# A change to a kernel

A Trainium2 kernel in raw Bass. Each change is traced through the code before it is run; then its result is given, and at the end why.

## The inputs

From the reference program:

~~~python
D_MODEL = 2048
BATCH = 1
SEQ = 256
DEPTH = 1
CHUNK = 64
D_MIX = D_MODEL
D_LRU = D_MIX // 2
D_POOL = D_MIX - D_LRU
LRU_HEADS = 16
LRU_HEAD_DIM = D_LRU // LRU_HEADS
CONV_WIDTH = 4
LRU_C = 8.0
POOL_WINDOWS = (2, 4, 8, 16)
POOL_GROUPS = len(POOL_WINDOWS)
POOL_GROUP_DIM = D_POOL // POOL_GROUPS
D_FF = ((8 * D_MODEL + 3 * 256 - 1) // (3 * 256)) * 256
N_MOD = 6
EPS = 1e-6
RET_HEADS = 4
RET_HEAD_DIM = 256
RET_WIDTH = RET_HEADS * RET_HEAD_DIM
RET_CHUNK = 128
RET_ROPE_THETA = 10000.0
MOBA_HEADS = 8
MOBA_HEAD_DIM = 128
MOBA_WIDTH = MOBA_HEADS * MOBA_HEAD_DIM
MOBA_BLOCK = 256
MOBA_TOPK = 3
MOBA_Q_CHUNK = 64
ROPE_THETA = 500000.0
ROT_DIM = MOBA_HEAD_DIM // 4
D_FF_2 = 5632
CONV_WIDTH_2 = 3
IN_SIZES = (RET_WIDTH, RET_WIDTH, RET_WIDTH, RET_WIDTH,
            MOBA_WIDTH, MOBA_WIDTH, MOBA_WIDTH,
            D_MODEL, D_MODEL)
IN_TOTAL = sum(IN_SIZES)
_drawn_inputs = setup_inputs
def setup_inputs(seed=0):
    out = dict(first_inputs(seed))
    for name, value in second_inputs(seed + 1).items():
        if name != "x":
            out[name + "_2"] = value
    return out
def setup_inputs(seed=0):
    import zlib
    import numpy as np
    out = dict(_drawn_inputs(seed))
    spreads = {}
    factors = {'g_norm_mix': 3.073,
     'b_conv': 3.804,
     'b_rg_a': 8.0,
     'b_rg_i': 8.0,
     'g_norm_ffn': 3.075,
     'ret_norm_w_2': 3.356,
     'conv_b_2': 8.0}
    for name, (base, spread) in spreads.items():
        noise = np.random.default_rng([zlib.crc32(name.encode()), seed]).standard_normal(out[name].shape)
        drawn = base * np.exp(spread * noise) if base else spread * noise
        out[name] = __import__('jax').numpy.asarray(drawn.astype(out[name].dtype))
    for name, factor in factors.items():
        out[name] = (out[name] * factor).astype(out[name].dtype)
    return out
~~~

## The kernel

This version passes the check below. Parts that the changes do not touch are left out, as marked.

~~~python
from contextlib import ExitStack
import concourse.bass as bass
import concourse.mybir as mybir
import numpy as np
F32 = mybir.dt.float32
F32R = mybir.dt.float32r
ACT = mybir.ActivationFunctionType
ALU = mybir.AluOpType
AX = mybir.AxisListType
P = 128
T = 256
D = 2048
DB = D // P
SLAB = 256
CHUNKS = 4
KT = DB // CHUNKS
RAW = 8
RING = 4
EPS = 1e-6
D_LRU = D // 2
LRU_HEAD = 64
LB = D_LRU // P
# ... lines 23 to 27 left out
N_MOD = 6
# ... lines 29 to 34 left out
IN_SLABS = (2 * D_LRU + D_LRU) // SLAB
OUT_SLABS = D // SLAB
IN2_SLABS = (4 * 1024 + 3 * 1024 + 2 * D) // SLAB
ADA_COLS = 1024
ADA_PARTS = N_MOD * D // ADA_COLS
ADA_FIRST = ADA_PARTS - 1
# ... lines 41 to 58 stand in the diff
IN2_ORDER = [*range(16, 28), *range(0, 16), *range(28, 44)]
V_SLABS = [*range(8, 12), *range(20, 24)]
# ... lines 61 to 83 left out
def build(nc, dram, out):
    ctx = ExitStack()
    def at(name, shape, offset, dt=F32):
        return nc.alloc_sbuf_tensor_at(name, shape, dt, offset=offset)
    top = 16512
    def place(size):
        nonlocal top
        where, top = top, top + size
        return where
    raw = at("raw", [P, RAW, KT, SLAB], place(RAW * KT * SLAB * 4))
    split = at("split", [P, RING, KT, 2, SLAB], place(RING * KT * 2 * SLAB * 4), F32R)
    H_AT = place(DB * 2 * T * 4)
    h_s = at("h_s", [P, DB, 2, T], H_AT, F32R)
    MID = place(DB * 2 * T * 4)
    x_t = at("x_t", [P, DB, T], place(DB * T * 4))
    low = at("low", [P, 2, 2, T], place(2 * 2 * T * 4))
    val_at = place(2 * 2 * T * 4)
    val = at("val", [P, 2, 2, T], val_at)
    val4 = at("val4", [P, 4, T], val_at)
    par = at("par", [P, N_PARAMS], place(N_PARAMS * 4))
    mod = at("mod", [P, N_MOD * DB], place(N_MOD * DB * 4))
# ... lines 105 to 110 stand in the diff
    lam_q = at("lam_q", [P, LB], place(32))
# ... lines 112 to 114 left out
    inv_n = at("inv_n", [P, 16], place(64))
# ... lines 116 to 121 left out
    RSTD = place(1024)
    rstd = at("rstd", [P, T], RSTD)
    F = place(0)
# ... lines 125 to 131 left out
    o_r = at("o_r", [P, LB, 2, T], MID, F32R)
# ... lines 133 to 149 stand in the diff
    o_m = at("o_m", [P, MOBA_HEADS, 2, T], F, F32R)
# ... lines 151 to 168 left out
    def col(name, k=0, n=1):
        a = PARAMS[name][0] + k
        return par[:, a:a + n]
    ps = ctx.enter_context(nc.psum_tensor("ps", [P, 2, 2, 512], F32))
# ... lines 173 to 178 stand in the diff
    hi_ready = sem("hi_ready")
# ... lines 180 to 182 left out
    evacuated = sem("evacuated")
    params_loaded = sem("params_loaded")
# ... lines 185 to 187 left out
    ident_loaded = sem("ident_loaded")
# ... lines 189 to 194 stand in the diff
    mod_ready = sem("mod_ready")
# ... lines 196 to 205 left out
    norm_t = sem("norm_t")
    norm_hi = sem("norm_hi")
    h_ready = sem("h_ready")
# ... lines 209 to 256 left out
    S_IN = 0
    S_OUT = S_IN + IN_SLABS
    S_FFN = S_OUT + OUT_SLABS
    FFN_SPAN = sum(2 * n + OUT_SLABS for n in FFN_GROUPS)
    S_IN2 = S_FFN + FFN_SPAN
    S_MERGE = S_IN2 + IN2_SLABS
# ... lines 263 to 266 left out
        S, pairs = first, 0
# ... lines 268 to 279 left out
    def _(sp):
        sp.dma_start(par[:, :], dram["params"]).then_inc(params_loaded, 16)
        def load(pair, c, src, kt=KT):
            if not (isinstance(pair, int) and pair == 0):
                sp.wait_ge(lo_ready, 2 * CHUNKS * pair + c - RAW + 1)
            sp.dma_start(raw[:, c, 0:kt, :].rearrange("p k n -> p (k n)"), src).then_inc(raw_loaded[c], 16)
# ... lines 286 to 288 left out
        def load_ada(slot, n, i):
            part = ADA_ORDER[n]
            rows = slice(2 * i * P, 2 * i * P + 2 * P)
            src = dram["w_ada"][rows, part * ADA_COLS:(part + 1) * ADA_COLS] if part < ADA_FIRST else \
                dram["w_ada_late"][rows, part - ADA_FIRST]
            sp.dma_start(ada_slot(slot), src.rearrange("(k p) n -> p k n", p=P)).then_inc(ada_loaded[slot], 16)
        for piece in range(EARLY * PIECES):
# ... lines 296 to 309 stand in the diff
            elif S < S_FFN:
                src = dram["w_out"][S - S_OUT, c]
# ... lines 312 to 335 left out
        for j in range(4):
            sp.wait_ge(out_ready, j + 1)
            sp.dma_start(out.rearrange("(b p) t -> p b t", p=P)[:, 4 * j:4 * j + 4, :], out_t[:, 4 * j:4 * j + 4, :])\
              .then_inc(stored, 16)
        sp.wait_ge(stored, 64)
# ... lines 341 to 362 stand in the diff
                    .then_inc(side_loaded, 16)
        pool.wait_ge(chunk_used, CHUNKS * S_FFN)
        pool.dma_start(rope_r[:, :, :], dram["rope_r"]).then_inc(tables_loaded, 16)
        pool.dma_start(rope_m[:, :, :], dram["rope_m"]).then_inc(tables_loaded, 16)
# ... lines 367 to 370 left out
    def _(pe):
        def slab(S, s, acts, kt=KT, guard=None, tok=False, rides=False, after=None):
# ... lines 373 to 382 left out
        def multiply(G, slot, s, acts, k0, kt, first, last, tok=False):
            pe.wait_ge(lo_ready, G + 1)
            for k in range(kt):
                start, stop = first and k == 0, last and k == kt - 1
                for b in range(2):
# ... lines 388 to 392 left out
                    else:
                        pe.matmul(ps[:, s, b, :], split[:, slot, k, 0, b * P:(b + 1) * P],
                                  acts[:, k0 + k, :, :].rearrange("p h t -> p (h t)"), start=start, stop=False)
# ... lines 396 to 434 stand in the diff
            if n == 2:
                pe.wait_ge(gf_added, OUT_SLABS)
                pe.matmul(pm[1][:, T:2 * T], ones[:, :], ssq_gf[:, 0, :], start=True, stop=False)
                pe.matmul(pm[1][:, T:2 * T], ones[:, :], ssq_gf[:, 1, :], start=False, stop=True)
            pe.matmul(pm[1][:, 0:T], ones[:, :], ssq[:, 0, :], start=True, stop=False)
            pe.matmul(pm[1][:, 0:T], ones[:, :], ssq[:, 1, :], start=False, stop=True).then_inc(ssq_summed, 1)
        def normed(k, n=None):
            def guard(c):
                if n is not None and c == 2:
# ... lines 444 to 458 stand in the diff
                pe.wait_ge(side_loaded, 16 * 5)
# ... lines 460 to 466 left out
        def pool_product(g):
            pe.wait_ge(pooled, g + 1)
            if g == 0:
                pe.wait_ge(gates_read, 4)
            else:
                pe.wait_ge(pool_ready, g)
# ... lines 473 to 491 stand in the diff
                if g == 0:
# ... lines 493 to 591 left out
        pe.wait_ge(ret_ready, RET_HEADS)
# ... lines 593 to 602 stand in the diff
            slab(S_OUT2 + q, q, h_s, guard=merged if q == 0 else None)
# ... lines 604 to 606 left out
        ffn(S_FFN2, 3, 4, mid_s, h_s, n_in=3)
    @block.scalar
    def _(act):
        def convert(pair, s, c, kt=KT):
            G = 2 * CHUNKS * pair + CHUNKS * s + c
            act.wait_ge(raw_loaded[CHUNKS * s + c], 16 * (pair + 1))
            if not (isinstance(pair, int) and G < RING):
                act.wait_ge(chunk_used, G - RING + 1)
            act.activation(split[:, c, 0:kt, 0, :], raw[:, CHUNKS * s + c, 0:kt, :], ACT.Copy).then_inc(hi_ready, 1)
        def copy_low(E, s, used):
            act.wait_ge(chunk_used, used)
# ... lines 618 to 624 stand in the diff
                    convert(pair, 1, c, kt_next)
                else:
                    convert(pair + 1, 0, c, kt_next)
                if mid is not None:
                    mid(c)
            S = 2 * pair + s
            copy_low(S + offset[0], s, CHUNKS * S + CHUNKS)
        def last_turn(pair, s):
            S = 2 * pair + s
            copy_low(S + offset[0], s, CHUNKS * S + CHUNKS)
        def copy_row(n):
# ... lines 636 to 645 stand in the diff
            if pre is not None:
                k_h, dst, gains = pre
                for b in range(2 * j, 2 * j + 2):
                    act.activation(dst[:, b, 0, :], x_t[:, b, :], ACT.Copy, scale=gains[:, b:b + 1]).then_inc(norm_hi, 1)
# ... lines 650 to 655 left out
        def root(n):
            act.wait_ge(var_ready, n + 1)
            if n == 2:
                act.activation(rstd_h[:, :], rstd_h[:, :], ACT.Sqrt)
# ... lines 660 to 674 stand in the diff
                act.wait_ge(ssq_added, j - 1)
            act.activation(val[:, j % 2, :, :], x_t[:, 2 * j:2 * j + 2, :], ACT.Square).then_inc(squared, 1)
        root(0)
        act.wait_ge(lam_abs, 1)
        act.activation(lam_e[:, :], lam_p[:, :], ACT.Exp, scale=-1.0).then_inc(lam_exp, 1)
        copy_row(0)
# ... lines 681 to 693 stand in the diff
                blk = 2 * q + b
                act.activation(gate_r[:, blk, :], pm[b][:, 0:T], ACT.Sigmoid, bias=col("b_rg_a", blk))
                last = act.activation(gate_i[:, blk, :], pm[b][:, T:2 * T], ACT.Sigmoid, bias=col("b_rg_i", blk))
            last.then_inc(gates_read, 1)
        def lru_decay(half):
# ... lines 699 to 704 left out
            for blk in range(4 * half, 4 * half + 4):
                last = act.activation(gate_r[:, blk, :], gate_r[:, blk, :], ACT.Exp, scale=lam_8[:, blk:blk + 1])
# ... lines 707 to 731 stand in the diff
            act.activation(mid_s[:, LB + 2 * j:LB + 2 * j + 2, 0, :], xc[:, 2 * j:2 * j + 2, :], ACT.Copy).then_inc(y_hi, 1)
        def pool_high(g):
            act.wait_ge(pool_mm, g + 1)
            if g == 1:
                act.wait_ge(mult_sq, 2)
            for b in range(2):
                ins = act.activation(mid_s[:, 2 * g + b, 0, :], pm[0][:, b * T:(b + 1) * T], ACT.Copy,
# ... lines 739 to 752 stand in the diff
        def ffn(first, n_sq, pre=None):
            for g, gu, n, down, kt, pairs in groups(first):
                def hidden_pair(i, kt_next=KT, mid=None):
# ... lines 756 to 762 stand in the diff
                            act.activation(conv_o[:, 0, :, :], conv_o[:, 0, :, :], ACT.Silu).then_inc(act_done, 1)
# ... lines 764 to 767 left out
                done = 0
# ... lines 769 to 775 stand in the diff
                with act.Fori(done, n - 1) as i:
# ... lines 777 to 785 left out
                        def mid(c):
                            if c == 0 and q >= 1:
                                square(n_sq, q - 1, pre)
# ... lines 789 to 838 left out
        for q in range(IN2_SLABS):
            turn((S_IN2 + q) // 2, q % 2, mid=second_mid(q))
            if 24 <= q < 28:
                act.wait_ge(qkv_stored, q + 1)
                act.activation(g_r[:, 2 * (q - 24):2 * (q - 24) + 2, :], g_r[:, 2 * (q - 24):2 * (q - 24) + 2, :],
                               ACT.Silu).then_inc(act_done, 1)
# ... lines 845 to 851 stand in the diff
            for c in range(CHUNKS):
                if s == 0:
                    convert(pair, 1, c)
# ... lines 855 to 865 stand in the diff
        square(3, OUT_SLABS - 1, pre_2)
# ... lines 867 to 869 left out
    def _(dve):
        steps = Steps()
        def own(ins):
            ins.then_inc(dve_step, 1)
            dve.wait_ge(dve_step, steps.next())
        def convert(pair, s, c, kt=KT):
            G = 2 * CHUNKS * pair + CHUNKS * s + c
# ... lines 877 to 886 stand in the diff
                if scale == "columns":
                    for b in range(2):
                        ins = dve.tensor_scalar(dst[:, b, :], both[:, b, :], rstd_col[:, b:b + 1], None, ALU.mult)
                else:
# ... lines 891 to 897 stand in the diff
                    convert(pair, 1, c, kt_next)
                else:
                    convert(pair + 1, 0, c, kt_next)
                if mid is not None:
                    mid(c)
            evacuate(2 * pair + s + offset[0], s, dst, scale)
        def finish_ada(n):
# ... lines 905 to 915 stand in the diff
            if j == 0:
# ... lines 917 to 928 left out
        def inverse(n):
            dve.wait_ge(std_ready, n + 1)
            own(dve.reciprocal(rstd[:, :], rstd[:, :]))
# ... lines 932 to 952 stand in the diff
                xs = x_t[:, 2 * k + b, :]
                if gate is None:
                    ins = dve.tensor_tensor(xs, xs, dst_val[:, b, :], ALU.add)
                else:
                    ins = dve.scalar_tensor_tensor(out=xs, in0=dst_val[:, b, :],
# ... lines 958 to 965 stand in the diff
        inv_rms(0)
# ... lines 967 to 978 left out
        own(dve.scalar_tensor_tensor(out=lam_p[:, :], in0=lam_p[:, :], scalar=1.0, in1=lam_z[:, :],
                                     op0=ALU.add, op1=ALU.mult))
        own(dve.tensor_scalar(lam_e[:, :], lam, 0.0, None, ALU.min))
        own(dve.scalar_tensor_tensor(out=lam_z[:, :], in0=lam_p[:, :], scalar=-2.0, in1=lam_e[:, :],
                                     op0=ALU.mult, op1=ALU.add))
        own(dve.tensor_scalar(lam_8[:, :], lam_z[:, :], LRU_C, None, ALU.mult))
        dve.tensor_scalar(lam_n8[:, :], lam_z[:, :], -LRU_C, None, ALU.mult).then_inc(lam_ready, 1)
        def modulated_gain(scale, name, first, n):
# ... lines 987 to 1006 stand in the diff
                for b in range(2):
# ... lines 1008 to 1018 left out
        def multiplier(half):
            r = slice(4 * half, 4 * half + 4)
            buf = a_sq[:, :, :]
            dve.wait_ge(decays, half + 1)
            own(dve.tensor_tensor(buf, gate_r[:, r, :], gate_r[:, r, :], ALU.mult))
            dve.scalar_tensor_tensor(out=lru_t[:, r, :].rearrange("p b t -> p (b t)"), in0=buf.rearrange("p b t -> p (b t)"),
                                     scalar=1.0, in1=lru_t[:, r, :].rearrange("p b t -> p (b t)"),
                                     op0=ALU.add, op1=ALU.mult).then_inc(mult_sq, 1)
        def input_gate(half):
            r = slice(4 * half, 4 * half + 4)
            own(dve.tensor_tensor(gate_i[:, r, :], gate_i[:, r, :], xc[:, r, :], ALU.mult))
# ... lines 1030 to 1041 left out
        def y_low(j):
            dve.wait_ge(y_hi, j + 1)
            dve.tensor_tensor(mid_s[:, LB + 2 * j:LB + 2 * j + 2, 1, :], xc[:, 2 * j:2 * j + 2, :],
                              mid_s[:, LB + 2 * j:LB + 2 * j + 2, 0, :].bitcast(F32), ALU.subtract).then_inc(y_ready, 1)
# ... lines 1046 to 1064 stand in the diff
            dve.wait_ge(pool_hi, g + 1)
            for b in range(2):
                ins = dve.scalar_tensor_tensor(out=mid_s[:, 2 * g + b, 1, :], in0=pm[0][:, b * T:(b + 1) * T],
                                               scalar=col("ls_pool", 2 * g + b), in1=mid_s[:, 2 * g + b, 0, :].bitcast(F32),
                                               op0=ALU.mult, op1=ALU.subtract)
# ... lines 1070 to 1103 stand in the diff
            for b in range(2 * j, 2 * j + 2):
                dve.wait_ge(norm_hi, DB * k_h + b + 1)
                dve.scalar_tensor_tensor(out=dst[:, b, 1, :], in0=x_t[:, b, :], scalar=gains[:, b:b + 1],
                                         in1=dst[:, b, 0, :].bitcast(F32), op0=ALU.mult, op1=ALU.subtract).then_inc(h_ready, 1)
# ... lines 1108 to 1117 left out
        def residual_turn(S, k, gate, n_norm, pair, s, kt_next=KT, mid=None, last=False, pre=None):
# ... lines 1119 to 1149 left out
        def out_mid(q):
# ... lines 1151 to 1157 stand in the diff
            residual_turn(S_OUT + q, q, 2, 1, (S_OUT + q) // 2, q % 2, mid=out_mid(q))
        dve.wait_ge(mod_ready, 10)
# ... lines 1160 to 1179 left out
        def ffn(first, n_sq, gate, mid_s=mid_s, pre=None):
            scale = rstd if first == S_FFN2 else None
            for g, gu, n, down, kt, pairs in groups(first):
# ... lines 1183 to 1204 left out
                if first == S_FFN and g == 0:
# ... lines 1206 to 1212 stand in the diff
                        if c == 2:
                            variance(3)
                        if c == 3:
                            inverse(3)
# ... lines 1217 to 1245 left out
        ffn(S_FFN, 2, 5, pre=(2, h_s, gain))
# ... lines 1247 to 1366 left out
        for m in range(OUT_SLABS):
            pair, s = (S_MERGE + m) // 2, m % 2
            for c in range(CHUNKS):
# ... lines 1370 to 1373 left out
                if c == 1:
                    if m == 0:
# ... lines 1376 to 1390 stand in the diff
            residual_turn(S_OUT2 + q, q, None, 3, (S_OUT2 + q) // 2, q % 2, pre=(3, mid_s, col("ffn_norm_w_2", 0, DB)))
# ... lines 1392 to 1446 left out
        at = 0
# ... lines 1448 to 1456 left out
    dram = {k[3:]: nc.dram_tensor(k, v.shape, F32, kind="ExternalInput").ap() for k, v in arrays.items()}
# ... lines 1458 to 1461 left out
~~~

## The check

Each version is built for the chip and then run in the instruction-level simulator with its race detector on. The run must end, and the outputs must be finite and agree with the reference within bounds. A version can fail by a data race, a semaphore race, a deadlock, NaN or inf, wrong values, a read of memory that it has not written, or a refusal by the build. The simulator fills memory that was never written with NaN and refuses most reads of bytes that still belong to an earlier tile.

## Change 1, to the kernel above

~~~diff
--- before.py
+++ after.py
@@ -41,18 +41,24 @@
 RIDE_PARTS = range(ADA_FIRST, ADA_PARTS)
 ADA_ORDER = (2, 0, 3, 1, 4, 5, 8, 6, 9, 7, 10, 11)
 PIECES = DB // 2
-EARLY = 4
-EARLY_RING = 5
-LATE_RING = 3
+EARLY = 2
+EARLY_RING = 4
+LATE_RING = 2
+HALF_SLABS = 8
+HALF_CHUNKS = 2 * HALF_SLABS
+LATE_PIECES = (ADA_PARTS - 4) * PIECES
+FILL_BEFORE, FILL_AFTER = 2, 4
+def _early(G):
+    half, r = divmod(G, HALF_CHUNKS)
+    return r // 2, 2 * half + r % 2
 def _rides():
-    at = []
-    for n in range(EARLY, ADA_PARTS):
-        if n < 10:
-            at += [12 * (n - EARLY) + d for d in (0, 1, 2, 4, 5, 6, 8, 9)]
-        else:
-            at += [CHUNKS * 20 + 20 * (n - 10) + 2 * d for d in range(PIECES)]
+    at = list(range(HALF_CHUNKS))
+    at += [HALF_CHUNKS + r + r // 4 for r in range(6 * PIECES)]
+    at += [CHUNKS * 20 - 1] * (FILL_BEFORE + FILL_AFTER)
+    at += [CHUNKS * 20 + 2 + 2 * r for r in range(2 * PIECES - FILL_BEFORE - FILL_AFTER)]
     return at
 RIDE_AT = _rides()
+FILLERS = range(8 * PIECES + FILL_BEFORE, 8 * PIECES + FILL_BEFORE + FILL_AFTER)
 LAST_RIDE = {n: RIDE_AT[PIECES * (n - EARLY) + PIECES - 1] for n in range(EARLY, ADA_PARTS)}
 RIDE_SLABS = (LAST_RIDE[ADA_PARTS - 1] + 3) // CHUNKS + 1
 IN_ORDER = [*range(0, 4), *range(8, 12), *range(4, 8)]
@@ -105,6 +111,7 @@
     ident = at("ident", [P, P], place(P * 4))
     ones = at("ones", [P, P], place(P * 4))
     gain = at("gain", [P, DB], place(DB * 4))
+    c_act = at("c_act", [P, DB], place(DB * 4))
     sel = at("sel", [P, 2], place(32))
     lam_e = at("lam_e", [P, LB], place(32))
     lam_z = at("lam_z", [P, LB], place(32))
@@ -133,17 +140,16 @@
     v_r = at("v_r", [P, 2, 1024], MID + 16384)
     g_r = at("g_r", [P, LB, T], MID + 24576)
     sig_m = at("sig_m", [P, DB, T], MID + 16384)
+    WPAD = 16
     ride = at("ride", [P, LATE_RING, 2, ADA_COLS], F)
     ride_2 = at("ride_2", [P, EARLY_RING - LATE_RING, 2, ADA_COLS], MID + 16384)
-    row = at("row", [P, 512], F + 24576)
-    c_pad = at("c_pad", [P, DB, 32], F + 26624)
+    pool_x = at("pool_x", [P, 4, 2, WPAD + T], F + 16384)
+    row = at("row", [P, 512], F + 25088)
     w_pool = at("w_pool_sb", [P, 4, 2, 256], MID + 8192)
     PAD = CONV - 1
     xr_pad = at("xr_pad", [P, LB, PAD + T], F + 28672)
     lru_t = at("lru_t", [P, LB, T], F + 28672)
     xc = at("xc", [P, LB, T], F + 36960)
-    WPAD = 16
-    pool_x = at("pool_x", [P, 2, WPAD + T], F + 45152)
     pool_a = at("pool_a", [P, 2, WPAD + T], F + 45152 + 2176)
     pool_b = at("pool_b", [P, 2, WPAD + T], SSQ)
     qk_m = at("qk_m", [P, MOBA_HEADS, 2, T], F)
@@ -173,6 +179,16 @@
     pm = [ctx.enter_context(nc.psum_tensor(f"pm{k}", [P, 512], F32)) for k in range(4)]
     def ada_slot(slot):
         return ride[:, slot, :, :] if slot < LATE_RING else ride_2[:, slot - LATE_RING, :, :]
+    def ada_place(piece):
+        first_late = 4 * PIECES
+        if piece < first_late:
+            return piece % EARLY_RING, piece // EARLY_RING + 1, piece - EARLY_RING + 1
+        slot, turn = (piece - first_late) % LATE_RING, (piece - first_late) // LATE_RING
+        before = first_late // EARLY_RING
+        last = piece - LATE_RING if turn else first_late - EARLY_RING + slot
+        return slot, before + turn + 1, last + 1
+    def scaled(k, b):
+        return xc[:, b - LB, :] if k == 0 and b >= LB else val4[:, b % 4, :]
     def sem(name):
         return ctx.enter_context(nc.semaphore(name))
     raw_loaded = [sem(f"raw_loaded{k}") for k in range(RAW)]
@@ -189,6 +205,7 @@
     constants = sem("constants")
     ada_loaded = [sem(f"ada_loaded{k}") for k in range(EARLY_RING)]
     c_ready = sem("c_ready")
+    rows_ready = sem("rows_ready")
     ada_multiplied = sem("ada_multiplied")
     row_copied = sem("row_copied")
     ada_turned = sem("ada_turned")
@@ -296,14 +313,21 @@
             if piece >= EARLY_RING:
                 sp.wait_ge(ada_multiplied, piece - EARLY_RING + 1)
             load_ada(piece % EARLY_RING, piece // PIECES, piece % PIECES)
-        for c in range(2 * CHUNKS):
-            load(0, c, dram["w_in"][c // CHUNKS, c % CHUNKS])
+        for G in range(RAW):
+            slab, c = _early(G)
+            load(0, G, dram["w_in"][slab, c])
         done_pairs = -(-(RIDE_SLABS * CHUNKS + RAW) // (2 * CHUNKS))
         for G in range(RAW, done_pairs * 2 * CHUNKS):
             for r, at in enumerate(RIDE_AT):
                 if at == G - RAW:
-                    sp.wait_ge(ada_multiplied, EARLY * PIECES + max(r - LATE_RING + 1, 0))
-                    load_ada(r % LATE_RING, EARLY + r // PIECES, r % PIECES)
+                    piece = EARLY * PIECES + r
+                    slot, _, free = ada_place(piece)
+                    sp.wait_ge(ada_multiplied, free)
+                    load_ada(slot, piece // PIECES, piece % PIECES)
+            if G < 2 * HALF_CHUNKS:
+                slab, c = _early(G)
+                load(G // (2 * CHUNKS), G % (2 * CHUNKS), dram["w_in"][slab, c])
+                continue
             S, c = G // CHUNKS, G % CHUNKS
             if S < S_OUT:
                 src = dram["w_in"][S, c]
@@ -341,22 +365,16 @@
     @block.gpsimd
     def _(pool):
         pool.memset(ones[:, :], 1.0).then_inc(constants, 1)
-        pool.memset(sel[:, :], 0.0).then_inc(constants, 1)
-        pool.memset(c_pad[:, :, :], 0.0).then_inc(constants, 1)
-        for h in range(2):
-            pool.wait_ge(constants, 3 + h)
-            pool.memset(sel[64 * h:64 * h + 64, h:h + 1], 1.0).then_inc(constants, 1)
-        pool.wait_ge(constants, 5)
         pool.memset(rg_a[:, :, :], 0.0).then_inc(constants, 1)
         pool.memset(rg_i[:, :, :], 0.0).then_inc(constants, 1)
         pool.memset(xr_pad[:, :, 0:PAD], 0.0).then_inc(constants, 1)
-        pool.memset(pool_x[:, :, 0:WPAD], 0.0).then_inc(constants, 1)
+        pool.memset(pool_x[:, :, :, 0:WPAD], 0.0).then_inc(constants, 1)
         pool.memset(pool_a[:, :, 0:WPAD], 0.0).then_inc(constants, 1)
         for n in range(16):
             pool.memset(inv_n[:, n:n + 1], 1.0 / (n + 1)).then_inc(constants, 1)
         pool.dma_start(ident[:, :], dram["ident"]).then_inc(ident_loaded, 16)
         pool.dma_start(w_pool[:, :, :, :], dram["w_pool"].rearrange("g (k p) n -> p g k n", p=P)).then_inc(side_loaded, 16)
-        pool.wait_ge(constants, 7)
+        pool.wait_ge(constants, 3)
         for w, sb in ((dram["w_rg_a"], rg_a), (dram["w_rg_i"], rg_i)):
             for k in range(2):
                 pool.dma_start(sb[64 * k:64 * k + 64, :, 64 * k:64 * k + 64], w[k].rearrange("h i j -> i h j"))\
@@ -396,39 +414,39 @@
                         mm = pe.matmul(ps[:, s, b, 0:T], split[:, slot, k, 1, b * P:(b + 1) * P],
                                        acts[:, k0 + k, 0, :], start=False, stop=stop)
             mm.then_inc(chunk_used, 1)
-        offset = [0]
+        offset = [HALF_SLABS]
         def evac_count_of(S):
             return S + offset[0]
-        def multiply_ada(n, i, slot, times):
-            if i == 0 and n > 0:
-                pe.wait_ge(row_copied, n)
+        def multiply_ada(piece):
+            n, i = piece // PIECES, piece % PIECES
+            slot, times, _ = ada_place(piece)
+            if i == 0 and n >= 2:
+                pe.wait_ge(mod_ready, n - 1)
             pe.wait_ge(ada_loaded[slot], 16 * times)
-            piece = ada_slot(slot)
+            src = ada_slot(slot)
             for e in range(2):
+                k = 2 * i + e
                 for h in range(2):
                     g = 32 * (2 * h + e)
                     if ADA_ORDER[n] < ADA_FIRST:
-                        moving = piece[:, e, 512 * h:512 * h + 512]
+                        moving = src[:, e, 512 * h:512 * h + 512]
                     else:
-                        moving = piece[:, e, :].rearrange("q (p j) -> q j p", j=8)[:, 4 * h:4 * h + 4, :]
-                    mm = pe.matmul(pm[2][g:g + 32, :], c_pad[:, 2 * i + e, :], moving,
+                        moving = src[:, e, :].rearrange("q (p j) -> q j p", j=8)[:, 4 * h:4 * h + 4, :]
+                    mm = pe.matmul(pm[2 + n % 2][g:g + 1, :], c_act[:, k:k + 1], moving,
                                    start=(i == 0), stop=(i == PIECES - 1))
             mm.then_inc(ada_multiplied, 1)
         def turn_ada(n):
             pe.wait_ge(row_copied, n + 1)
-            if n >= 1:
-                pe.wait_ge(mod_ready, n)
             for j in range(4):
-                mm = pe.matmul(pm[3][:, 2 * j:2 * j + 2], row[:, j * P:(j + 1) * P], sel[:, :], start=True, stop=True)
+                mm = pe.matmul(pm[2 + n % 2][:, 2 * j:2 * j + 2], row[:, j * P:(j + 1) * P], sel[:, :],
+                               start=True, stop=True)
             mm.then_inc(ada_turned, 1)
         def ride_along(G):
             for r, at in enumerate(RIDE_AT):
-                if at == G:
-                    slot = r % LATE_RING
-                    before = len(range(slot, EARLY * PIECES, EARLY_RING))
-                    multiply_ada(EARLY + r // PIECES, r % PIECES, slot, before + r // LATE_RING + 1)
+                if at == G and EARLY * PIECES + r not in FILLERS:
+                    multiply_ada(EARLY * PIECES + r)
             for n, at in LAST_RIDE.items():
-                if at + 2 == G:
+                if at + 2 == G and n != 3:
                     turn_ada(n)
         def sum_squares(n):
             pe.wait_ge(ssq_added, OUT_SLABS * (n + 1))
@@ -444,15 +462,15 @@
                     sum_squares(n)
                 pe.wait_ge(h_ready, DB * k + KT * (c + 1))
             return guard
-        pe.wait_ge(constants, 5)
+        pe.wait_ge(constants, 1)
         pe.wait_ge(c_ready, 1)
-        for n in range(EARLY):
-            for i in range(PIECES):
-                piece = n * PIECES + i
-                multiply_ada(n, i, piece % EARLY_RING, piece // EARLY_RING + 1)
-                if (n, i) == (0, 4):
-                    sum_squares(0)
-            turn_ada(n)
+        pe.wait_ge(rows_ready, 7)
+        for piece in range(EARLY * PIECES):
+            multiply_ada(piece)
+            if piece == 4:
+                sum_squares(0)
+            if piece % PIECES == PIECES - 1:
+                turn_ada(piece // PIECES)
         def gates(q):
             pe.wait_ge(conv_ready, q + 1)
             if q == 0:
@@ -473,19 +491,38 @@
             for b in range(2):
                 for k in range(2):
                     mm = pe.matmul(pm[0][:, b * T:(b + 1) * T], w_pool[:, g, k, b * P:(b + 1) * P],
-                                   val[:, g % 2, k, :], start=(k == 0), stop=(k == 1))
+                                   pool_x[:, g, k, WPAD:], start=(k == 0), stop=(k == 1))
             mm.then_inc(pool_mm, 1)
+        def half_slab(E, after=None):
+            if E >= 2:
+                pe.wait_ge(evacuated, E - 1)
+            for c in range(2):
+                k0 = KT * (2 * (E // HALF_SLABS) + c)
+                if E % HALF_SLABS == 0:
+                    pe.wait_ge(h_ready, k0 + KT)
+                multiply(2 * E + c, (2 * E + c) % RING, E % 2, h_s, k0, KT, c == 0, c == 1)
+                ride_along(2 * E + c)
+        for E in range(HALF_SLABS):
+            half_slab(E)
+        turn_ada(3)
         for q in range(IN_SLABS):
-            slab(S_IN + q, q % 2, h_s, guard=normed(0) if q == 0 else None, rides=True)
+            if q < HALF_SLABS:
+                half_slab(HALF_SLABS + q)
+            else:
+                slab(S_IN + q, q % 2, h_s, rides=True)
             if 1 <= q <= 4:
                 gates(q - 1)
-            if 5 <= q <= 8:
-                pool_product(q - 5)
+            if q == 6:
+                pool_product(0)
+            if 8 <= q <= 10:
+                pool_product(q - 7)
         def mixed(c):
             pe.wait_ge(pool_ready if c < 2 else y_ready, 2 * (c % 2 + 1))
         for q in range(OUT_SLABS):
             slab(S_OUT + q, q % 2, mid_s, guard=mixed if q == 0 else None, rides=True)
         sum_squares(1)
+        for piece in FILLERS:
+            multiply_ada(piece)
         def ffn(first, k_h, n_sq, h_s, mid_s, n_in=None):
             for g, gu, n, down, kt, pairs in groups(first):
                 done = 0
@@ -593,10 +630,10 @@
         pe.wait_ge(moba_ready, MOBA_HEADS)
         with pe.Fori(0, OUT_SLABS) as m:
             for s, acts in ((0, o_r), (1, o_m)):
-                pe.wait_ge(evacuated, m * 2 + S_MERGE + s - 1)
+                pe.wait_ge(evacuated, m * 2 + HALF_SLABS + S_MERGE + s - 1)
                 for c in range(2):
                     multiply(m * CHUNKS + CHUNKS * S_MERGE + 2 * s + c, 2 * s + c, s, acts, c * KT, KT, c == 0, c == 1)
-        offset[0] = OUT_SLABS
+        offset[0] = HALF_SLABS + OUT_SLABS
         def merged(c):
             pe.wait_ge(merged_ready, 2 * (c + 1))
         for q in range(2):
@@ -618,7 +655,7 @@
             if not (isinstance(E, int) and E < 2):
                 act.wait_ge(evacuated, E - 1)
             act.activation(low[:, s, :, :], ps[:, s, :, T:2 * T], ACT.Copy).then_inc(low_copied, 1)
-        offset = [0]
+        offset = [HALF_SLABS]
         def turn(pair, s, mid=None, kt_next=KT):
             for c in range(CHUNKS):
                 if s == 0:
@@ -636,10 +673,10 @@
             act.wait_ge(ada_multiplied, PIECES * (n + 1))
             if n >= 1:
                 act.wait_ge(ada_turned, n)
-            act.activation(row[:, :], pm[2][:, :], ACT.Copy).then_inc(row_copied, 1)
-        def copy_rides(S, c):
+            act.activation(row[:, :], pm[2 + n % 2][:, :], ACT.Copy).then_inc(row_copied, 1)
+        def copy_rides(G):
             for n, at in LAST_RIDE.items():
-                if at + 1 == CHUNKS * S + c:
+                if at + 1 == G and n != 3:
                     copy_row(n)
         def square(n, j, pre=None):
             act.wait_ge(x_updated, OUT_SLABS * (n - 1) + j + 1)
@@ -660,15 +697,14 @@
             act.activation(rstd[:, :], rstd[:, :], ACT.Sqrt).then_inc(std_ready, 1)
         def norm_block(k, shift, b):
             act.wait_ge(norm_t, DB * k + b + 1)
-            act.activation(h_s[:, b, 0, :], val4[:, b % 4, :], ACT.Identity,
+            act.activation(h_s[:, b, 0, :], scaled(k, b), ACT.Identity,
                            bias=mod[:, shift * DB + b:shift * DB + b + 1]).then_inc(norm_hi, 1)
         def norm(n, k, shift):
             root(n)
             for b in range(DB):
                 norm_block(k, shift, b)
         act.wait_ge(params_loaded, 16)
-        act.wait_ge(constants, 3)
-        act.activation(c_pad[:, :, 0], col("c", 0, DB), ACT.Silu).then_inc(c_ready, 1)
+        act.activation(c_act[:, :], col("c", 0, DB), ACT.Silu).then_inc(c_ready, 1)
         act.wait_ge(x_loaded, 16)
         for j in range(OUT_SLABS):
             if j >= 2:
@@ -681,13 +717,25 @@
         copy_row(1)
         for b in range(LB):
             norm_block(0, 0, b)
-        copy_row(2)
-        convert(0, 0, 0)
-        copy_row(3)
+            if b in (3, 5, 7):
+                convert(0, 0, (b - 3) // 2)
+        convert(0, 0, 3)
+        def half_turn(E, mid=None):
+            for c in range(2):
+                G = 2 * E + c
+                ahead = G + RING
+                convert(ahead // (2 * CHUNKS), ahead // CHUNKS % 2, ahead % CHUNKS)
+                copy_rides(G)
+                if mid is not None:
+                    mid(c)
+            if E == HALF_SLABS - 1:
+                copy_row(3)
+            copy_low(E, E % 2, 2 * E + 2)
+        for E in range(HALF_SLABS):
+            half_turn(E)
+        act.wait_ge(mod_ready, 4)
         for b in range(LB, DB):
             norm_block(0, 0, b)
-            if b in (8, 11, 14):
-                convert(0, 0, (b - 5) // 3)
         def sigmoids(q):
             act.wait_ge(gates_mm, q + 1)
             for b in range(2):
@@ -707,25 +755,26 @@
             last.then_inc(decays, 1)
         def first_mid(q):
             def mid(c):
-                copy_rides(S_IN + q, c)
+                if q >= HALF_SLABS:
+                    copy_rides(CHUNKS * (S_IN + q) + c)
                 if c == 0 and 2 <= q <= 5:
                     sigmoids(q - 2)
-                if c == 2 and q in (5, 6):
-                    lru_decay(q - 5)
-                if c == 0 and q in (7, 8):
-                    half = q - 7
+                if c == 1 and q in (6, 7):
+                    lru_decay(q - 6)
+                if c == 0 and q in (8, 9):
+                    half = q - 8
                     act.wait_ge(mult_sq, half + 1)
                     act.activation(lru_t[:, 4 * half:4 * half + 4, :], lru_t[:, 4 * half:4 * half + 4, :], ACT.Sqrt)\
                        .then_inc(mult_ready, 1)
-                if c == 1 and 6 <= q <= 9:
-                    pool_high(q - 6)
+                if c == 1 and q in (7, 9, 10, 11):
+                    pool_high((7, 9, 10, 11).index(q))
                 if c == 0 and q >= 9:
                     gelu(q - 9)
                 if c == 2 and q >= 9:
                     y_high(q - 9)
             return mid
         def gelu(j):
-            act.wait_ge(evacuated, 8 + j + 1)
+            act.wait_ge(evacuated, HALF_SLABS + 8 + j + 1)
             act.activation(val[:, j % 2, :, :], val[:, j % 2, :, :], ACT.Gelu_apprx_tanh).then_inc(gelu_ready, 1)
         def y_high(j):
             act.wait_ge(y_full, j + 1)
@@ -739,14 +788,17 @@
                                      scale=col("ls_pool", 2 * g + b))
             ins.then_inc(pool_hi, 1)
         for q in range(IN_SLABS):
-            turn(q // 2, q % 2, mid=first_mid(q))
+            if q < HALF_SLABS:
+                half_turn(HALF_SLABS + q, first_mid(q))
+            else:
+                turn(q // 2, q % 2, mid=first_mid(q))
         gelu(3)
         y_high(3)
         for q in range(OUT_SLABS):
             def mid(c):
                 if c == 0 and q >= 1:
                     square(1, q - 1)
-                copy_rides(S_OUT + q, c)
+                copy_rides(CHUNKS * (S_OUT + q) + c)
             turn((S_OUT + q) // 2, q % 2, mid)
         square(1, OUT_SLABS - 1)
         norm(1, 1, 3)
@@ -756,7 +808,7 @@
                     pair = i + gu // 2
                     def up_mid(c):
                         if c == 0 and first == S_FFN:
-                            act.wait_ge(evacuated, pair * 2 + 1)
+                            act.wait_ge(evacuated, pair * 2 + (HALF_SLABS + 1))
                             act.activation(val[:, 0, :, :], val[:, 0, :, :], ACT.Silu).then_inc(act_done, 1)
                         elif c == 0:
                             act.wait_ge(val_ready, i + (pairs + 1))
@@ -769,7 +821,7 @@
                 if first == S_FFN and g == 0:
                     done = (RIDE_SLABS + 2 - S_FFN) // 2
                     for i in range(done):
-                        hidden_pair(i, mid=lambda slab, c: copy_rides(S_FFN + slab, c))
+                        hidden_pair(i, mid=lambda slab, c: copy_rides(CHUNKS * (S_FFN + slab) + c))
                 elif g == 0:
                     done = 1
                     hidden_pair(0, mid=lambda slab, c: root(3) if (slab, c) == (0, 2) else None)
@@ -845,7 +897,7 @@
             if q >= 28:
                 k = q - 28
                 sg, j = (sig_r, k) if k < 8 else (sig_m, k - 8)
-                act.wait_ge(evacuated, S_IN2 + q + 1)
+                act.wait_ge(evacuated, HALF_SLABS + S_IN2 + q + 1)
                 act.activation(sg[:, 2 * j:2 * j + 2, :], val[:, q % 2, :, :], ACT.Sigmoid).then_inc(act_done, 1)
         for m in range(OUT_SLABS):
             pair, s = (S_MERGE + m) // 2, m % 2
@@ -855,11 +907,11 @@
                 else:
                     convert(pair + 1, 0, c)
                 if c == 1:
-                    copy_low(S_MERGE + 2 * m, 0, CHUNKS * (S_MERGE + m) + 2)
-            copy_low(S_MERGE + 2 * m + 1, 1, CHUNKS * (S_MERGE + m) + 4)
+                    copy_low(HALF_SLABS + S_MERGE + 2 * m, 0, CHUNKS * (S_MERGE + m) + 2)
+            copy_low(HALF_SLABS + S_MERGE + 2 * m + 1, 1, CHUNKS * (S_MERGE + m) + 4)
             act.wait_ge(merged_t, m + 1)
             act.activation(h_s[:, 2 * m:2 * m + 2, 0, :], val[:, 0, :, :], ACT.Copy).then_inc(merged_hi, 1)
-        offset[0] = OUT_SLABS
+        offset[0] = HALF_SLABS + OUT_SLABS
         pre_2 = (3, mid_s, col("ffn_norm_w_2", 0, DB))
         for q in range(OUT_SLABS):
             turn((S_OUT2 + q) // 2, q % 2, lambda c: square(3, q - 1, pre_2) if c == 0 and q >= 1 else None)
@@ -877,10 +929,13 @@
             dve.wait_ge(hi_ready, G + 1)
             dve.tensor_tensor(split[:, c, 0:kt, 1, :], raw[:, CHUNKS * s + c, 0:kt, :],
                               split[:, c, 0:kt, 0, :].bitcast(F32), ALU.subtract).then_inc(lo_ready, 1)
-        def evacuate(E, s, dst, scale=None):
+        def evacuate(E, s, dst, scale=None, plus=None):
             dve.wait_ge(low_copied, E + 1)
             both = low[:, s, :, :]
-            if scale is None:
+            if plus is not None:
+                own(dve.tensor_tensor(both, ps[:, s, :, 0:T], both, ALU.add))
+                ins = dve.tensor_tensor(dst, both, plus, ALU.add)
+            elif scale is None:
                 ins = dve.tensor_tensor(dst, ps[:, s, :, 0:T], both, ALU.add)
             else:
                 own(dve.tensor_tensor(both, ps[:, s, :, 0:T], both, ALU.add))
@@ -891,7 +946,7 @@
                     ins = dve.tensor_tensor(dst, both, scale[:, :].unsqueeze(1).to_broadcast([P, 2, T]), ALU.mult)
             ins.then_inc(evacuated, 1)
             dve.wait_ge(evacuated, E + 1)
-        offset = [0]
+        offset = [HALF_SLABS]
         def turn(pair, s, dst, mid=None, kt_next=KT, scale=None):
             for c in range(CHUNKS):
                 if s == 0:
@@ -905,11 +960,11 @@
             part = ADA_ORDER[n]
             dve.wait_ge(ada_turned, n + 1)
             dve.tensor_tensor(mod[:, part * 8:part * 8 + 8].rearrange("p (h j) -> p h j", h=2),
-                              pm[3][:, 0:8].rearrange("p (j h) -> p h j", h=2),
+                              pm[2 + n % 2][:, 0:8].rearrange("p (j h) -> p h j", h=2),
                               col("b_ada", part * 8, 8).rearrange("p (h j) -> p h j", h=2), ALU.add).then_inc(mod_ready, 1)
-        def finish_rides(S, c):
+        def finish_rides(G):
             for n, at in LAST_RIDE.items():
-                if at + 3 == CHUNKS * S + c:
+                if at + 3 == G and n != 3:
                     finish_ada(n)
         def add_squares(n, j):
             dve.wait_ge(squared, OUT_SLABS * n + j + 1)
@@ -932,21 +987,24 @@
         def inv_rms(n):
             variance(n)
             inverse(n)
+        def norm_scaled(k, b):
+            if b >= 4 and not (k == 0 and b >= LB):
+                dve.wait_ge(h_ready, DB * k + b - 3)
+            return dve.scalar_tensor_tensor(out=scaled(k, b), in0=x_t[:, b, :], scalar=gain[:, b:b + 1],
+                                            in1=rstd[:, :], op0=ALU.mult, op1=ALU.mult)
+        def norm_low(k, shift, b):
+            dve.wait_ge(norm_hi, DB * k + b + 1)
+            dve.scalar_tensor_tensor(out=h_s[:, b, 1, :], in0=scaled(k, b),
+                                     scalar=mod[:, shift * DB + b:shift * DB + b + 1],
+                                     in1=h_s[:, b, 0, :].bitcast(F32), op0=ALU.add, op1=ALU.subtract).then_inc(h_ready, 1)
         def norm(k, shift, blocks, after=lambda b: None):
-            def lo(b):
-                dve.wait_ge(norm_hi, DB * k + b + 1)
-                dve.scalar_tensor_tensor(out=h_s[:, b, 1, :], in0=val4[:, b % 4, :],
-                                         scalar=mod[:, shift * DB + b:shift * DB + b + 1],
-                                         in1=h_s[:, b, 0, :].bitcast(F32), op0=ALU.add, op1=ALU.subtract).then_inc(h_ready, 1)
             for b in blocks:
-                if b >= 4:
-                    dve.wait_ge(h_ready, DB * k + b - 3)
-                dve.scalar_tensor_tensor(out=val4[:, b % 4, :], in0=x_t[:, b, :], scalar=gain[:, b:b + 1],
-                                         in1=rstd[:, :], op0=ALU.mult, op1=ALU.mult).then_inc(norm_t, 1)
+                norm_scaled(k, b).then_inc(norm_t, 1)
                 if b > blocks[0]:
-                    lo(b - 1)
-                after(b)
-            lo(blocks[-1])
+                    norm_low(k, shift, b - 1)
+                    after(b - 1)
+            norm_low(k, shift, blocks[-1])
+            after(blocks[-1])
             dve.wait_ge(h_ready, DB * k + blocks[-1] + 1)
         def residual(S, gate, k, dst_val):
             for b in range(2):
@@ -958,8 +1016,13 @@
                                                    scalar=mod[:, gate * DB + 2 * k + b:gate * DB + 2 * k + b + 1],
                                                    in1=xs, op0=ALU.mult, op1=ALU.add)
             return ins
-        dve.wait_ge(params_loaded, 16)
+        own(dve.memset(sel[:, :], 0.0))
+        for g in range(4):
+            dve.memset(sel[32 * g:32 * g + 1, g // 2:g // 2 + 1], 1.0).then_inc(rows_ready, 1)
+        for k in range(2, 4):
+            dve.memset(pm[k][:, :], 0.0).then_inc(rows_ready, 1)
         dve.wait_ge(c_ready, 1)
+        dve.nop().then_inc(rows_ready, 1)
         dve.wait_ge(x_loaded, 16)
         for j in range(OUT_SLABS):
             add_squares(0, j)
@@ -987,20 +1050,38 @@
             own(dve.scalar_tensor_tensor(out=gain[:, first:first + n], in0=mod[:, scale * DB + first:scale * DB + first + n],
                                          scalar=1.0, in1=col(name, first, n), op0=ALU.add, op1=ALU.mult))
         def first_converts(b):
-            if b in (9, 12, 15):
-                convert(0, 0, (b - 6) // 3)
+            if b in (3, 5, 7):
+                convert(0, 0, (b - 3) // 2)
+        def partial(q):
+            return xr_pad[:, 2 * q:2 * q + 2, PAD:] if q < 4 else pool_x[:, q - 4, :, WPAD:]
+        def half_converts(E, c):
+            ahead = 2 * E + c + RING
+            convert(ahead // (2 * CHUNKS), ahead // CHUNKS % 2, ahead % CHUNKS)
+            finish_rides(2 * E + c)
         finish_ada(0)
         finish_ada(1)
         dve.wait_ge(mod_ready, 2)
         modulated_gain(1, "g_norm_mix", 0, LB)
-        norm(0, 0, range(LB))
-        finish_ada(2)
-        dve.wait_ge(mod_ready, 3)
-        modulated_gain(1, "g_norm_mix", LB, LB)
-        convert(0, 0, 0)
-        finish_ada(3)
-        dve.wait_ge(mod_ready, 4)
-        norm(0, 0, range(LB, DB), first_converts)
+        norm(0, 0, range(LB), first_converts)
+        convert(0, 0, 3)
+        dve.wait_ge(constants, 22)
+        for E in range(HALF_SLABS):
+            for c in range(2):
+                half_converts(E, c)
+                if (E, c) == (5, 0):
+                    dve.wait_ge(mod_ready, 3)
+                    modulated_gain(1, "g_norm_mix", LB, LB)
+                if (E, c) >= (6, 0):
+                    for b in range(LB + 2 * (2 * E + c - 12), LB + 2 * (2 * E + c - 12) + 2):
+                        norm_scaled(0, b).then_inc(norm_t, 1)
+            if E == HALF_SLABS - 1:
+                finish_ada(3)
+                dve.wait_ge(mod_ready, 4)
+            evacuate(E, E % 2, partial(E))
+        for b in range(LB, DB):
+            norm_low(0, 0, b)
+        dve.wait_ge(h_ready, DB)
+        own(dve.memset(pool_b[:, :, 0:WPAD], 0.0))
         def conv(q):
             for j in range(CONV):
                 tap = CONV - 1 - j
@@ -1046,19 +1127,19 @@
         def windows(g):
             w = WINDOWS[g]
             bufs = (pool_a, pool_b)
-            src, n = pool_x, 1
+            x = pool_x[:, g, :, :]
+            src, n = x, 1
             for j in range(g + 1):
                 dst = bufs[j % 2]
                 own(dve.tensor_tensor(dst[:, :, WPAD:], src[:, :, WPAD:], src[:, :, WPAD - n:WPAD - n + T], ALU.add))
                 src, n = dst, 2 * n
             head = src[:, :, WPAD:WPAD + w - 1]
             for b in range(2):
-                ins = dve.tensor_tensor(val[:, g % 2, b, 0:w - 1], head[:, b, :], inv_n[:, 0:w - 1], ALU.mult)
+                ins = dve.tensor_tensor(head[:, b, :], head[:, b, :], inv_n[:, 0:w - 1], ALU.mult)
             own(ins)
-            own(dve.tensor_tensor(val[:, g % 2, :, 0:w - 1], val[:, g % 2, :, 0:w - 1],
-                                  pool_x[:, :, WPAD:WPAD + w - 1], ALU.subtract))
-            dve.scalar_tensor_tensor(out=val[:, g % 2, :, w - 1:T], in0=src[:, :, WPAD + w - 1:WPAD + T], scalar=1.0 / w,
-                                     in1=pool_x[:, :, WPAD + w - 1:WPAD + T], op0=ALU.mult, op1=ALU.subtract)\
+            own(dve.tensor_tensor(x[:, :, WPAD:WPAD + w - 1], head, x[:, :, WPAD:WPAD + w - 1], ALU.subtract))
+            dve.scalar_tensor_tensor(out=x[:, :, WPAD + w - 1:], in0=src[:, :, WPAD + w - 1:], scalar=1.0 / w,
+                                     in1=x[:, :, WPAD + w - 1:], op0=ALU.mult, op1=ALU.subtract)\
                .then_inc(pooled, 1)
             dve.wait_ge(pooled, g + 1)
         def pool_low(g):
@@ -1070,34 +1151,36 @@
             ins.then_inc(pool_ready, 1)
         def first_mid(q):
             def mid(c):
-                finish_rides(S_IN + q, c)
-                if c == 0 and q in (6, 7):
-                    multiplier(q - 6)
-                if c == 2 and q in (6, 7):
-                    input_gate(q - 6)
+                if q >= HALF_SLABS:
+                    finish_rides(CHUNKS * (S_IN + q) + c)
+                if c == 0 and q in (7, 8):
+                    multiplier(q - 7)
+                if (q, c) in ((7, 1), (8, 2)):
+                    input_gate(q - 7)
                 if c == 1 and q in (8, 9):
                     recurrence(q - 8)
-                if c == 1 and 6 <= q <= 9:
-                    pool_low(q - 6)
+                if c == 1 and q in (7, 9, 10, 11):
+                    pool_low((7, 9, 10, 11).index(q))
+                if c == 3 and q in (8, 9):
+                    windows(q - 6)
                 if c == 1 and q >= 9:
                     gated(q - 9)
                 if c == 3 and q >= 9:
                     y_low(q - 9)
             return mid
-        dve.wait_ge(constants, 26)
-        own(dve.memset(pool_b[:, :, 0:WPAD], 0.0))
         for q in range(IN_SLABS):
-            if q < 4:
-                dst = xr_pad[:, 2 * q:2 * q + 2, PAD:]
-            elif q < 8:
-                dst = pool_x[:, :, WPAD:]
+            if q < HALF_SLABS:
+                E, mid = HALF_SLABS + q, first_mid(q)
+                for c in range(2):
+                    half_converts(E, c)
+                    mid(c)
+                evacuate(E, E % 2, partial(q), plus=partial(q))
+                if q < 4:
+                    conv(q)
+                elif q in (5, 7):
+                    windows((q - 5) // 2)
             else:
-                dst = val[:, q % 2, :, :]
-            turn(q // 2, q % 2, dst, mid=first_mid(q))
-            if q < 4:
-                conv(q)
-            elif q < 8:
-                windows(q - 4)
+                turn(q // 2, q % 2, val[:, q % 2, :, :], mid=first_mid(q))
         gated(3)
         def pre_low(pre, j):
             k_h, dst, gains = pre
@@ -1151,7 +1234,7 @@
             def mid(c):
                 if c == 0 and q == 0:
                     y_low(3)
-                finish_rides(S_OUT + q, c)
+                finish_rides(CHUNKS * (S_OUT + q) + c)
             return mid
         dve.wait_ge(mod_ready, 6)
         for q in range(OUT_SLABS):
@@ -1206,7 +1289,7 @@
                     done = (RIDE_SLABS + 2 - S_FFN) // 2
                     for i in range(done):
                         def mid(slab, c):
-                            finish_rides(S_FFN + slab, c)
+                            finish_rides(CHUNKS * (S_FFN + slab) + c)
                         hidden_pair(i, mid=mid)
                 elif g == 0:
                     def mid(c):
@@ -1376,15 +1459,15 @@
                         dve.wait_ge(act_done, FB // 2 + 4 + 16)
                     if m >= 1:
                         dve.wait_ge(merged_ready, m)
-                    evacuate(S_MERGE + 2 * m, 0, val[:, 0, :, :])
+                    evacuate(HALF_SLABS + S_MERGE + 2 * m, 0, val[:, 0, :, :])
                     own(dve.tensor_tensor(val[:, 0, :, :], val[:, 0, :, :], sig_r[:, 2 * m:2 * m + 2, :], ALU.mult))
-            evacuate(S_MERGE + 2 * m + 1, 1, val[:, 1, :, :])
+            evacuate(HALF_SLABS + S_MERGE + 2 * m + 1, 1, val[:, 1, :, :])
             own(dve.tensor_tensor(val[:, 1, :, :], val[:, 1, :, :], sig_m[:, 2 * m:2 * m + 2, :], ALU.mult))
             dve.tensor_tensor(val[:, 0, :, :], val[:, 0, :, :], val[:, 1, :, :], ALU.add).then_inc(merged_t, 1)
             dve.wait_ge(merged_hi, m + 1)
             dve.tensor_tensor(h_s[:, 2 * m:2 * m + 2, 1, :], val[:, 0, :, :],
                               h_s[:, 2 * m:2 * m + 2, 0, :].bitcast(F32), ALU.subtract).then_inc(merged_ready, 1)
-        offset[0] = OUT_SLABS
+        offset[0] = HALF_SLABS + OUT_SLABS
         dve.wait_ge(merged_ready, OUT_SLABS)
         own(dve.memset(up_pad[:, :, :, 0:PAD_2], 0.0))
         for q in range(OUT_SLABS):
~~~

### Trace

1. Hunks in order.
 - Constants: EARLY 2, rings 4/2, new `RIDE_AT`, new `FILLERS`.
 - Layout: `c_act`, `pool_x` for four groups, `row` moved, `c_pad` gone.
 - Helpers `ada_place` and `scaled`; semaphore `rows_ready`.
 - SP: reordered `w_in` loads, and ada slots from `ada_place`.
 - Pool engine: fewer memsets, new `constants` counts.
 - PE: one-column ada products into `pm[2 + n % 2]`, half slabs, a filler loop after `sum_squares(1)`.
 - ACT and DVE: half turns, `HALF_SLABS` evacuation offsets, norm split in two, `plus` in `evacuate`, windows in place.

2. Layout. `ride` takes 2·2·1024·4 = 16384 bytes, F to F+16384. `pool_x` takes 4·2·272·4 = 8704, ending at F+25088. `row` takes 2048, ending at F+27136. `xr_pad` starts at F+28672. `ride_2` has two slots, 16384 bytes, MID+16384 to MID+32768, and `w_pool` ends at MID+16384. These are disjoint. `c_act` adds 64 bytes below F; the sum past F cannot be formed from the printed lines.

3. `constants`. Increments are now ones, rg_a, rg_i, xr_pad, pool_x, pool_a, then 16 for `inv_n`: 22. `dve.wait_ge(constants, 22)` matches and stands before the first `evacuate` into `xr_pad`. The pool engine's wait for 3 covers rg_a and rg_i; PE's wait for 1 covers `ones`.

4. Does removing the DVE wait on `params_loaded` expose `par`? ACT waits for `params_loaded` 16, reads `par`, and raises `c_ready`; DVE waits for `c_ready` 1 before its later uses. Ordered.

5. `rows_ready`. Four `sel` memsets, two `pm` memsets and one nop give 7. A nop's increment is no completion signal (the Trainium skill's PSUM page), but 7 also needs all six memset increments, each attached to its own instruction. The zero of `sel` is closed by `own`.

6. Does a one-column product in each quadrant disturb another group? g is 0, 32, 64, 96, one group per quadrant, and `start=(i == 0)` clears only that quadrant of the bank. `sel` puts quadrants 0 and 1 in column 0, and 2 and 3 in column 1. The other partitions of `row` hold zeros or old finite turned values, multiplied by zero. Row n reuses the bank of row n-2, and `mod_ready, n - 1` says row n-2 was read. Sound.

7. Slots from `ada_place`. Piece 31: slot 3, times 8. Piece 32: slot 0, before = 8, times 9, last = 28, free = 29; piece 28 was indeed in slot 0. Piece 34: slot 0, times 10, free 33. The mapping holds provided that pieces are multiplied in order, because `free` is a count of `ada_multiplied`.

8. Half phase. Row 2 has `LAST_RIDE` 7, copied at 8, turned at 9, finished at 10. DVE waits for `mod_ready` 3 at (5, 0), which is G = 10, right after `finish_rides(10)`. Row 3 ends at G = 15; ACT `copy_row(3)`, PE `turn_ada(3)` and DVE `finish_ada(3)` precede what needs them. `half_slab(8)` waits for `h_ready` 12, raised by DVE `norm_low` after evacuation 7, with ACT's blocks after `mod_ready` 4. No cycle here.

9. `RIDE_AT`. Lengths: 16 + 48 + 6 + 10 = 80, matching 10 rows of 8. Index r stands for piece `EARLY * PIECES + r` = 16 + r. The six entries at `CHUNKS * 20 - 1` = 79 are r = 64..69, pieces 80..85. Two before and four after would make the delayed ones pieces 82..85.

10. Does `FILLERS` name those? It is `range(8 * PIECES + FILL_BEFORE, ...)` = range(66, 70). Both uses take piece numbers: `EARLY * PIECES + r not in FILLERS` and `multiply_ada(piece)`. So the pieces left out of the ride are 66..69, which are n = 8, i = 2..5, at r = 50..53. They are indices r in the definition and pieces in the use, off by 16.

11. Positions of these pieces, from `HALF_CHUNKS + r' + r' // 4` with r' = r - 16.
 - Piece 65 (r' 33): 16+33+8 = 57.
 - Piece 66 (r' 34): 58.
 - Piece 67 (r' 35): 59.
 - Piece 68 (r' 36): 16+36+9 = 61.
 - Piece 69: 62.
 - Piece 70 (r' 38): 63.

12. SP side. Piece 66, free 65, loads into slot 0 once 65 pieces are multiplied. Piece 67, free 66, loads once pieces 0..65 are done. Piece 68 is in slot 0 with free = 67, so at G - RAW = 61 SP executes `sp.wait_ge(ada_multiplied, 67)`. Pieces 0..65 give exactly 66 increments.

13. PE side. At G = 58, 59, 61 and 62 `ride_along` skips pieces 66..69. At G = 63 it calls `multiply_ada(70)`: slot (70-32)%2 = 0, times = 8 + 19 + 1 = 28. Slot 0 has received 8 early loads plus pieces 32, 34, ..., 66, which is 18, so 26 in all. PE waits on `ada_loaded[0]` for 448 with the value at 416.

14. Can anything else free either side? `ada_multiplied` is raised only by `multiply_ada` on PE. The filler loop that would multiply 66..69 stands after all `OUT_SLABS` slabs and `sum_squares(1)`, later in PE's stream. `ada_loaded` is raised only by SP's loads, and SP is stopped at piece 68. Chunk 63's weights come before SP's stop at G = 69, so PE does reach the wait. This is a closed cycle on every schedule.

15. Remaining places. Evacuation offsets: the first phase adds 8, then `HALF_SLABS + OUT_SLABS`; merge, gelu and sigmoid waits carry the same 8. In `windows`, `head` and `x` are updated in place with `own` between dependent steps, and `pool_product(g)` waits for `pooled`. `plus=partial(q)` reads and writes the same elements in order.

16. Weighing. The layout, counts and half phase close. The mismatch of `FILLERS` leaves SP waiting for `ada_multiplied` 67 and PE waiting for piece 70, in the out-projection slabs, before any output is stored. The forecast is a deadlock, independent of timing.

Verdict before the run: it deadlocks (chance of passing: 3 in 100).

### Result

The version deadlocked.

~~~text
DeadlockException: Deadlock detected!
simulate(): machine quiescent with 25 timeline(s) still parked — deadlock:
  Core 0: PE waits for SP, SP waits for PE.
  The program has branches, so an instruction said to be still to come may never run.
  Core 0: PE is stuck at I-3149 (Matmult, kernel.py:435): ada_loaded0 (Sem119) is 416 and must be >= 448. SP I-383 (DMACopy, kernel.py:311) would add 16, but SP is stuck at it; 13 more instructions would add to it.
  Core 0: SP is stuck at I-383 (DMACopy, kernel.py:311): ada_multiplied (Sem125) is 66 and must
~~~

## Trying a fix

Step 10 found the fault. Steps 12 and 13 give the message's numbers: PE, on `ada_loaded0`, has 416 and needs 448; SP sees `ada_multiplied` at 66, and its cut threshold is 67. `FILLERS` must add `EARLY * PIECES`, since both uses take piece numbers.

~~~diff
--- before.py
+++ after.py
@@ -59,5 +59,5 @@
     return at
 RIDE_AT = _rides()
-FILLERS = range(8 * PIECES + FILL_BEFORE, 8 * PIECES + FILL_BEFORE + FILL_AFTER)
+FILLERS = range((EARLY + 8) * PIECES + FILL_BEFORE, (EARLY + 8) * PIECES + FILL_BEFORE + FILL_AFTER)
 LAST_RIDE = {n: RIDE_AT[PIECES * (n - EARLY) + PIECES - 1] for n in range(EARLY, ADA_PARTS)}
 RIDE_SLABS = (LAST_RIDE[ADA_PARTS - 1] + 3) // CHUNKS + 1
~~~

`FILLERS` becomes 82..85. PE multiplies 80 and 81 at chunk 79, then 82..85 after `sum_squares(1)`, and 86 at chunk 82. SP may stop at piece 84 for count 83, but chunks through 86 are already loaded, so PE reaches the fillers. Piece 82 needs 34 loads in slot 0 and gets 34. No space changes. Faults in the later stages, which the deadlock kept from running, and overlaps in left-out layout lines remain the risk. Chance of passing: 88 in 100.

The patched version passed the check.

The pass confirms that, with `FILLERS` at 82 to 85, the cycle between SP and PE is gone and the later stages behind it also pass; the patched version was not run on a chip. The patch cures the fault: all pieces are again multiplied in the order that `ada_place` counts on. It adds no wait and gives up no part of the change.

## Why change 1 failed

`ada_place` gives a slot and two counts, `times` and `free`, and both are right only if pieces are loaded and multiplied in piece order. The rule comes from the code: each wait counts the pieces done and does not name one. Before the change nothing was held back from the ride, so ride order and piece order were the same by construction. The two waits form a cycle in the program itself, so a chip would hang too.

The trace in hindsight. Steps 10 to 14 decided it, and they hold. Step 7 had already stated the condition that failed, that pieces be multiplied in order. The 13 further instructions in the message also fit: after piece 68, slot 0 still takes the even pieces 70 to 94. Step 2 left the space total open; the build succeeded, which settles it for the builder. Steps 5, 6 and 15 concern code that also stands in the patched version.

To carry over. When a schedule defers some items by number, check whether the list holds schedule indices or item numbers, and run the ring's free and loaded counts across the first deferred item, since a count-based wait names no item and relies on the order in which the counted items are done.
